# A change to a kernel

A Trainium2 kernel in raw Bass. Each change is traced through the code before it is run; then its result is given, and at the end why.

## The inputs

From the reference program:

~~~python
D_MODEL = 1024
BATCH = 1
SEQ = 512
DEPTH = 1
DEC_BATCH = 8
DEC_SEQ = 4
PAST_LEN = 2048
PAGE_SIZE = 128
MIX_WIDTH = D_MODEL
GROUP_WIDTH = MIX_WIDTH // 4
CONV_W = 4
MOBA_HEADS = 4
MOBA_DH = GROUP_WIDTH // MOBA_HEADS
MOBA_BLOCK = 256
MOBA_TOPK = 3
MOBA_QBLOCK = 128
SSM_HEADS = 4
SSM_HEADDIM = GROUP_WIDTH // SSM_HEADS
SSM_GROUPS = 2
SSM_DSTATE = 128
SSM_CHUNK = 128
SSM_CONV_DIM = GROUP_WIDTH + 2 * SSM_GROUPS * SSM_DSTATE
HGRN_HEADS = 4
HGRN_DK = GROUP_WIDTH // HGRN_HEADS
HGRN_DV = GROUP_WIDTH // HGRN_HEADS
GDN_HEADS = 4
GDN_DK = GROUP_WIDTH // GDN_HEADS
GDN_DV = GROUP_WIDTH // GDN_HEADS
GDN_CONV_DIM = 3 * GROUP_WIDTH
LIN_CHUNK = 64
N_MEM = 256
X_HEADS = 4
X_DH = D_MODEL // X_HEADS
FFN_HIDDEN = -(-8 * D_MODEL // (3 * 256)) * 256
IN_COLS = sum(IN_SIZES)
kernel_name = 'hybrid_moba_ssd_hgrn2_gdn_decoder_step'
~~~

The reference program's inputs, by name, type and shape:

~~~text
x_prompt: float32 [1, 512, 1024]
x_sample: float32 [8, 4, 1024]
mem_prompt: float32 [1, 256, 1024]
cache_moba_k: float32 [1, 160, 128, 4, 64]
cache_moba_v: float32 [1, 160, 128, 4, 64]
page_table: int32 [8, 16]
cache_mem_k: float32 [1, 8, 256, 4, 256]
cache_mem_v: float32 [1, 8, 256, 4, 256]
state_ssm_conv: float32 [1, 8, 3, 768]
state_ssm: float32 [1, 8, 4, 64, 128]
state_hgrn: float32 [1, 8, 4, 64, 64]
state_gdn_conv: float32 [1, 8, 3, 768]
state_gdn: float32 [1, 8, 4, 64, 64]
n_mix_pre: float32 [1, 1024]
n_mix_post: float32 [1, 1024]
w_in: float32 [1, 1024, 3852]
w_out: float32 [1, 1024, 1024]
ssm_conv_w: float32 [1, 4, 768]
ssm_conv_b: float32 [1, 768]
ssm_dt_bias: float32 [1, 4]
ssm_a_log: float32 [1, 4]
ssm_d: float32 [1, 4]
ssm_norm: float32 [1, 256]
hgrn_lb_raw: float32 [1, 256]
hgrn_norm: float32 [1, 64]
gdn_conv_w: float32 [1, 4, 768]
gdn_a_log: float32 [1, 4]
gdn_dt_bias: float32 [1, 4]
gdn_norm: float32 [1, 64]
n_x_pre: float32 [1, 1024]
n_x_post: float32 [1, 1024]
mem_norm: float32 [1, 1024]
w_xq: float32 [1, 1024, 1024]
w_xkv: float32 [1, 1024, 2048]
w_xo: float32 [1, 1024, 1024]
n_f_pre: float32 [1, 1024]
n_f_post: float32 [1, 1024]
w_gu: float32 [1, 1024, 5632]
w_down: float32 [1, 2816, 1024]
~~~

## The kernel

This version passes the check below. Parts that the changes do not touch are left out, as marked.

~~~python
from contextlib import ExitStack
import concourse.bass as bass
from concourse import mybir
F32 = mybir.dt.float32
F32R = mybir.dt.float32r
I32 = mybir.dt.int32
ALU = mybir.AluOpType
ACT = mybir.ActivationFunctionType
AXX = mybir.AxisListType.X
P = 128
D = 1024
KD = D // P
SEQ = 512
NB, TS = 8, 4
NS = NB * TS
T = SEQ + NS
HT = T // 2
GW = D // 4
H = 4
DH = GW // H
PAGE, NPAGE = 128, 16
MOBA_BLOCK = 256
NBLK = PAGE * NPAGE // MOBA_BLOCK
PAST = PAGE * NPAGE
# ... lines 25 to 30 left out
SCALE = DH ** -0.5
XSCALE = XDH ** -0.5
SLOPE = [2.0 ** (-8.0 * (h + 1) / H) for h in range(H)]
C_MQ, C_MK, C_MV, C_Z, C_XBC, C_HQ, C_HF, C_HI, C_HG, C_GQKV, C_GZ = 0, 2, 4, 6, 8, 14, 16, 18, 20, 22, 28
# ... lines 35 to 37 left out
TILES = [(i * P, P, 7) for i in range(SEQ // P)] + [(SEQ, NS, 2)]
# ... lines 39 to 42 left out
def build(nc, a, o):
# ... lines 44 to 47 left out
    def S(name):
        if name not in sems:
            sems[name] = ctx.enter_context(nc.semaphore(name))
        return sems[name]
    with ctx:
        def sb(name, shape, dt=F32):
            return ctx.enter_context(nc.sbuf_tensor(name, shape, dt))
        def sb2(name, shape):
            at = (nc.sbuf_base + 31) // 32 * 32
            return sb(name, shape), nc.alloc_sbuf_tensor_at(name + "_parts", shape, F32R, offset=at)
        XT = sb("XT", [P, KD, T])
        XN, XN_R = sb2("XN", [P, KD * T])
        OM, OM_R = sb2("OM", [P, KD, T])
        PROJ, PROJ_R = sb2("PROJ", [P, NPROJ * T])
        NW, NH, WSZ = 3, 3, 8 * P
        W = sb("W", [P, NW * WSZ])
# ... lines 64 to 70 stand in the diff
        PTAB = sb("PTAB", [1, P], I32)
        PS = [ctx.enter_context(nc.psum_tensor(f"PS{i}", [P, 2, 512], F32)) for i in range(4)]
        def bank(i):
            return PS[i // 2][:, i % 2, :]
        def pair(i):
            return PS[i][:, :, 0:HT]
        def carve(buf, at, *shape):
            n = 1
            for s in shape:
                n *= s
            v = buf[:, at:at + n]
            if len(shape) == 2:
                v = v.rearrange("p (a b) -> p a b", b=shape[1])
            elif len(shape) == 3:
                v = v.rearrange("p (a b c) -> p a b c", b=shape[1], c=shape[2])
            return v
        class Carver:
            def __init__(self, buf, at=0, size=None):
                self.buf, self.at = buf, at
            def __call__(self, *shape):
                v = carve(self.buf, self.at, *shape)
                n = 1
                for s in shape:
                    n *= s
                self.at += n
                assert self.at <= self.buf.shape[1], (self.at, self.buf.shape)
                return v
        proj = PROJ[:, :].rearrange("p (c t) -> p c t", t=T)
        xn = XN[:, :].rearrange("p (c t) -> p c t", t=T)
        c = Carver(CN)
# ... lines 101 to 114 left out
        sm = Carver(SM, NROWS)
# ... lines 116 to 146 left out
        def raw_chunk(n):
            return W[:, n % NW * WSZ:n % NW * WSZ + chunks[n][1] * chunks[n][2]]
        def load_chunks(eng, n0, n1):
            for n in range(n0, n1):
                src, nk, ncol, _, _ = chunks[n]
# ... lines 152 to 156 left out
        def split_hi(s, upto, end=None):
            for n in range(parts_made["hi"], min(upto, len(chunks) if end is None else end)):
                _, nk, ncol, _, _ = chunks[n]
                s.wait_ge(S(f"weights_in{n % NW}"), 16 * (n // NW + 1))
                if n >= NH:
                    s.wait_ge(S(chunks[n - NH][3]), chunks[n - NH][4])
                nc.scalar.activation(W_HI[:, n % NH, 0:nk * ncol], raw_chunk(n), ACT.Copy)\
                    .then_inc(S("weights_hi"), 1)
                parts_made["hi"] = n + 1
        def split_lo(g, upto):
            for n in range(parts_made["lo"], min(upto, len(chunks))):
                _, nk, ncol, _, _ = chunks[n]
                g.wait_ge(S("weights_hi"), n + 1)
                nc.gpsimd.tensor_tensor(W_LO[:, n % NH, 0:nk * ncol], raw_chunk(n),
                                        W_HI[:, n % NH, 0:nk * ncol].bitcast(F32), ALU.subtract).then_inc(S("weights_split"), 1)
                parts_made["lo"] = n + 1
        def weights(pe, n):
            _, nk, ncol, _, _ = chunks[n]
            pe.wait_ge(S("weights_split"), n + 1)
            return [b[:, n % NH, 0:nk * ncol].rearrange("p (k n) -> p k n", n=ncol) for b in (W_HI, W_LO)]
# ... lines 177 to 182 left out
        def tr(out, in_, k):
            return nc.tensor.transpose(out, in_, ident[0:k, 0:k])
# ... lines 185 to 187 left out
        def link(ins, e="v"):
            links[e] += 1
            ins.then_inc(S(chain_name[e]), 1)
            chain_eng[e].wait_ge(S(chain_name[e]), links[e])
        def after(eng, name):
            eng.wait_ge(S("stage_ended"), 3 * (STAGES.index(name) + 1))
        V, A, G = nc.vector, nc.scalar, nc.gpsimd
        cumtok = sm(NT, 8)
        rsq = sb("RSQ", [P, T])
        mp_dist = rsq[:, 0:SEQ]
# ... lines 198 to 207 left out
        rows_t = SC[0:H, 4 * T:8 * T].rearrange("p (c t) -> p c t", t=T)
        rows_d = OM[0:H, 2:4, :]
        rawc = carve(SC, 0, 4, T)
        cw_in = carve(SC, 16 * T, 12, 27)
        cw_out = OM[0:27, 0:3, :].rearrange("p a b -> p (a b)")[:, 0:12 * P]
        m = Carver(SC)
        kvs = m(2 * GW)
        kvtok = m(4, 2 * GW)
        mp_s = m(4, SEQ)
        mp_pt = OM[:, 2:4, 0:SEQ]
# ... lines 218 to 224 stand in the diff
        ms_kown = m(2, NS)
        ms_gate = m(8)
        ms_gt = m(8, 8)
        ms_eq = m(8, 8)
# ... lines 229 to 234 stand in the diff
        ms_qp = m(2, NB, 32)
        ms_o = ms_qp.rearrange("p a b c -> p a (b c)")
        ms_vown = m(2 * P)
        ms_pown = m(P)
        ms_rowtmp = sm(NS)
        mr = sm(1)
        tr_ = sm(1)
        g8 = sm(NB)
        cr = sm(1)
        ltm = sm(8, 8)
        xc = proj[:, C_XBC:C_XBC + 6, :]
# ... lines 246 to 248 left out
        m = Carver(SC, NS)
# ... lines 250 to 258 left out
        s_g = carve(SC, 8528, 2 * P), carve(SC, 8528 + 2 * P, 2 * P)
        s_h0 = carve(XN, 4 * T, NB, 2, P)
        s_dec = sm(2, NB)
        m = Carver(SC)
        h_b = proj[:, C_HF:C_HF + 2, :]
# ... lines 264 to 269 left out
        m = Carver(SC)
# ... lines 271 to 282 left out
        g_norm = XN[0:H, 1216:1216 + T], SC[0:H, 8528:8528 + T]
        m = Carver(XN, 4 * T)
# ... lines 285 to 289 left out
        memt = carve(SC, 0, KD, MEM)
        memn = carve(SC, KD * MEM, KD, MEM)
# ... lines 292 to 295 left out
        m = Carver(SC)
        cx_s = m(4, MEM)
        cx_pt = m(2, 2, SEQ)
# ... lines 299 to 302 left out
        cx_o = carve(SC, 0, 2, D)
        cx_qp = carve(XN, 0, KD, NB, 32)
        cx_slots = [carve(PROJ, 6 * D + KD * T, 2 * D), carve(PROJ, 8 * D + KD * T, 2 * D), carve(SC, 9200 - 2 * D, 2 * D),
# ... lines 306 to 309 left out
        f_g = carve(SC, 14 * T, 2, T)
# ... lines 311 to 314 left out
        def pages_sem(n):
            return S(f"pages{n % NPG}_in"), 64 * (n // NPG + 1)
        def load_pages(eng, quarters):
            for n in quarters:
# ... lines 319 to 322 left out
                m_ = n - NPG
                if 0 <= m_ < 32:
                    eng.wait_ge(S("satt_turned"), 2 * m_ + 2)
                elif m_ >= 32:
# ... lines 327 to 329 left out
                for i in range(4):
                    eng.dma_start(pages[:, n % NPG, i, :],
# ... lines 332 to 334 left out
        def _(sp):
            def ld(dst, src, name):
                sp.dma_start(dst, src).then_inc(S(name), 16)
# ... lines 338 to 366 left out
            load_pages(sp, [n for n in range(NPG) if issuer(n) == "sync"])
            sp.dma_start(s_h0, a["state_ssm"][0].rearrange("b (c e) q n -> (e q) b c n", e=2)).then_inc(S("state_in"), 16)
            sp.wait_ge(S("kv_out"), NT)
            for kv in range(2):
                for i in range(4):
                    ld(o["moba_kp" if kv == 0 else "moba_vp"][0, 0].rearrange("s h d -> s (h d)")[i * P:(i + 1) * P, :],
                       kvtok[:, i, kv * GW:(kv + 1) * GW], "moba_kv_out")
                ld(o["moba_ks" if kv == 0 else "moba_vs"][0].rearrange("b t h d -> (b t) (h d)"),
                   kvs[0:NS, kv * GW:(kv + 1) * GW], "moba_kv_out")
            load_pages(sp, [n for n in range(NPG, 64) if issuer(n) == "sync"])
# ... lines 377 to 447 left out
        def g_prompt_table(g):
# ... lines 449 to 452 left out
            fill(mp_dist, [[-1, SEQ]], 384, 1, ALU.is_ge, NEG).then_inc(S("mp_table"), 1)
        def g_moba_tables(g):
# ... lines 455 to 469 left out
            G.tensor_copy(ms_bias[:, PAST:PAST + NS], ms_bias[:, PAST:PAST + NS].bitcast(I32)).then_inc(S("ms_tables"), 1)
        def tt(out, x, y, op):
            return V.tensor_tensor(out, x, y, op)
        def bc(ap, shape):
            return ap.to_broadcast(shape)
# ... lines 475 to 494 left out
        def root_scalar(s, n):
            SUMS["s"] += 1
            s.wait_ge(S("norm_sum"), SUMS["s"])
            A.activation(rsq[:, 0:n].rearrange("p (j t) -> p j t", j=2), PS[0][:, :, 0:n // 2], ACT.Sqrt,
                         bias=eps, scale=1.0 / D).then_inc(S("norm_root"), 1)
        def scale_vector(v, src, n, gain, dst, add=None, parts=None):
# ... lines 501 to 503 left out
            for k in range(KD):
# ... lines 505 to 509 left out
                else:
                    link(last)
                    tt(add[:, k, :], add[:, k, :], dst[:, k, :], ALU.add).then_inc(S("residual"), 1)
# ... lines 513 to 521 left out
        INPUTS = {
# ... lines 523 to 530 left out
        def part_hi(s, name, k):
            x, hi, _ = INPUTS[name]
# ... lines 533 to 535 left out
        def part_lo(v, name, k):
            x, hi, lo = INPUTS[name]
            v.wait_ge(S("part_hi"), IN_BEFORE[name] + k + 1)
            tt(lo(k), x(k), hi(k).bitcast(F32), ALU.subtract).then_inc(S("part_lo"), 1)
# ... lines 540 to 545 left out
        def operand(name, k, cols):
            _, hi, lo = INPUTS[name]
# ... lines 548 to 593 left out
        def gemm_scalar(s, name, ntile, dst):
            def even(i):
                A.activation(halves(dst(i)), pair(i % 4), ACT.Copy).then_inc(S("gemm_out_s"), 1)
            gemm_loop_scalar(s, name, ntile, even)
        def gemm_vector(v, name, ntile, dst):
            for i in range(1, ntile, 2):
                v.wait_ge(S("gemm_mm"), GEMM_MM[name] + i + 1)
                V.tensor_copy(halves(dst(i)), pair(i % 4)).then_inc(S("gemm_out_v"), 1)
# ... lines 602 to 613 left out
        def params_tensor(pe):
            pe.wait_ge(S("params_in"), 16 * 34)
            tr(bank(2)[:, 0:NROWS], rows_in[0:NROWS, :], NROWS).then_inc(S("turned"), 1)
# ... lines 617 to 632 left out
        def params_scalar(s):
            s.wait_ge(S("turned"), 11)
            scopy(ups[:, :, :, 0:3], bank(4)[:, 0:288].rearrange("p (c b w) -> p c b w", b=NB, w=3)).then_inc(S("turned_out_s"), 1)
# ... lines 636 to 643 left out
        def scopy(o_, i_):
            return A.activation(o_, i_, ACT.Copy)
# ... lines 646 to 685 left out
        def kv_tensor(pe):
            for i, (t0, w, _) in enumerate(TILES):
                for k in range(4):
                    last = tr(bank(i)[0:w, k * P:(k + 1) * P], proj[:, C_MK + k, t0:t0 + w], P)
                last.then_inc(S("kv_turned"), 1)
        def kv_vector(v):
            for i, (t0, w, _) in enumerate(TILES):
                v.wait_ge(S("kv_turned"), i + 1)
                dst = kvtok[:, i, :] if i < 4 else kvs[0:NS, :]
                V.tensor_copy(dst, bank(i)[0:w, :]).then_inc(S("kv_out"), 1)
        def mp_scores(pe, j):
# ... lines 697 to 699 left out
            r = slice((h % 2) * 64, (h % 2) * 64 + 64)
            nk = (i + 1) * P
            mm(bank(j % 2)[:, 0:nk], proj[r, C_MQ + h // 2, i * P:(i + 1) * P], proj[r, C_MK + h // 2, 0:nk], True, True)\
                .then_inc(S("att_scores"), 1)
        def mp_turn(pe, j):
# ... lines 705 to 708 left out
            for k in range(i + 1):
                last = tr(bank(2 + j % 2)[:, k * P:(k + 1) * P], mp_s[:, j % 4, k * P:(k + 1) * P], P)
            last.then_inc(S("att_turned"), 1)
        def mp_pv(pe, j):
# ... lines 713 to 716 left out
            for k in range(i + 1):
                last = mm(bank(4)[(h % 2) * 64:(h % 2) * 64 + 64, (h // 2) * P:(h // 2 + 1) * P],
                          kvtok[:, k, GW + h * DH:GW + (h + 1) * DH], mp_pt[:, j % 2, k * P:(k + 1) * P], k == 0, k == i)
# ... lines 720 to 736 left out
        def moba_prompt_vector(v):
# ... lines 738 to 741 left out
            def first_(j):
# ... lines 743 to 747 left out
                V.scalar_tensor_tensor(mp_s[:, j % 4, 0:nk], bank(j % 2)[:, 0:nk], SCALE / SLOPE[h], mp_dist[:, SEQ - nk:SEQ],
                                       ALU.mult, ALU.add).then_inc(S("mp_biased"), 1)
                v.wait_ge(S("mp_biased"), j + 1)
                link(V.tensor_reduce(mp_stat[:, 0, j:j + 1], mp_s[:, j % 4, 0:nk], AXX, ALU.max, negate=True))
                V.tensor_scalar(mp_stat[:, 0, j:j + 1], mp_stat[:, 0, j:j + 1], SLOPE[h], None, ALU.mult).then_inc(S("att_max"), 1)
            def second(j):
                nk = (j // H + 1) * P
                v.wait_ge(S("att_exp"), j + 1)
                link(V.reciprocal(mp_stat[:, 2, j:j + 1], mp_stat[:, 1, j:j + 1]))
# ... lines 757 to 774 left out
        def moba_prompt_scalar(s):
            yield
            s.wait_ge(S("conv_states_out"), 16 * 4)
            def ex(j):
                nk = (j // H + 1) * P
                s.wait_ge(S("att_max"), j + 1)
                A.activation(mp_s[:, j % 4, 0:nk], mp_s[:, j % 4, 0:nk], ACT.Exp, bias=mp_stat[:, 0, j:j + 1], scale=SLOPE[j % H],
                             accum_out=mp_stat[:, 1, j:j + 1]).then_inc(S("att_exp"), 1)
# ... lines 783 to 794 left out
        def moba_sample_tensor(pe):
            def turn(j):
# ... lines 797 to 801 left out
                for i in range(4):
                    last = tr(bank(5 + j % 2)[:, i * P:(i + 1) * P], pages[:, n % NPG, i, c_ * P:(c_ + 1) * P], P)
                last.then_inc(S("satt_turned"), 1)
            def score(j):
# ... lines 806 to 808 left out
                if j % 16 == 0:
                    pe.wait_ge(S("ms_scores_out"), j // 16 + 1)
# ... lines 811 to 823 left out
                    turn(j)
                yield
            for _ in range(4):
                yield
            pe.wait_ge(S("satt_exp"), 1)
            for i in range(4):
                if i >= 2:
                    pe.wait_ge(S("satt_pt_out"), i - 1)
                for k in range(4):
                    last = tr(bank(5 + i % 2)[:, k * P:(k + 1) * P], ms_s[:, (4 * i + k) * P:(4 * i + k + 1) * P], P)
# ... lines 834 to 840 stand in the diff
                mm(bank(7)[:, e * GW:(e + 1) * GW], ms_pown[0:NS, :], ms_vown[0:NS, :], e == 0, False)
            for n in range(32, 64):
                pg, e = divmod(n - 32, 2)
                pe.wait_ge(*pages_sem(n))
                for g_ in range(4):
                    r = slice(32 * g_, 32 * g_ + 32)
                    last = mm(bank(7)[r, e * GW:(e + 1) * GW], st_all[:, pg, r], pages[:, n % NPG, g_, :], False, pg == NPAGE - 1)
                last.then_inc(S("ms_values_used"), 1)
                yield
            yield
            pe.wait_ge(S("satt_o"), 1)
            pe.wait_ge(S("g_beta"), 6)
            pick = ident.rearrange("p (g e h t) -> p g e h t", e=2, h=H, t=TS)
            for e in range(2):
                for c_ in range(2):
                    for h2 in range(2):
                        last = mm(bank(5)[h2 * 64:h2 * 64 + 64, c_ * NS:(c_ + 1) * NS].rearrange("p (g e t) -> p g e t", e=2, t=TS)[:, :, e, :],
                                  ms_o[:, e, (2 * c_ + h2) * DH:(2 * c_ + h2 + 1) * DH], pick[:, :, e, 2 * c_ + h2, :], True, True)
            last.then_inc(S("satt_pv"), 1)
            yield
            yield
        def moba_rows_vector(v):
            v.wait_ge(S("ms_tables"), 1)
# ... lines 864 to 878 stand in the diff
            for h2 in range(2):
# ... lines 880 to 886 stand in the diff
            for e in range(2):
                last = V.tensor_copy(ms_qp.rearrange("p c (g e) r -> p c g e r", e=2)[:, :, :, e, 16 * e:16 * e + 16],
                                     ms_q.rearrange("p c (g e r) -> p c g e r", e=2, r=16)[:, :, :, e, :])
# ... lines 890 to 901 stand in the diff
            link(tt(ms_eq, gm, gn, ALU.is_equal))
            link(tt(ms_eq, ms_eq, ltm, ALU.mult))
# ... lines 904 to 932 stand in the diff
                    s.wait_ge(S("satt_turned"), j + 1)
                    if j >= 2:
                        s.wait_ge(S("satt_scored"), j - 1)
                    scopy(ms_kt[j % 2], bank(5 + j % 2)).then_inc(S("keys_turned_s"), 1)
                if j >= 2 and (j - 2) % 16 == 15:
                    s.wait_ge(S("satt_scored"), j - 1)
                    q = (j - 2) // 16
                    scopy(ms_s[:, q * 512:(q + 1) * 512], bank(7)).then_inc(S("ms_scores_out"), 1)
                yield
# ... lines 942 to 948 stand in the diff
                scopy(st_all[:, 4 * i:4 * i + 4, :], bank(5 + i % 2).rearrange("p (n k) -> p n k", k=P)).then_inc(S("satt_pt_out"), 1)
                yield
            s.wait_ge(S("satt_pt"), 5)
            scopy(ms_pown[0:NS, :], bank(5)[0:NS, 0:P]).then_inc(S("satt_pt_out"), 1)
            yield
            for _ in range(32 + 3):
                yield
        def rows_vector(v):
            v.wait_ge(S("consts"), 2)
            e, u, d = rows_t[:, 0:2, :], rows_t[:, 2:4, :], rows_d
# ... lines 959 to 969 left out
            link(V.reciprocal(rows[:, 2, :], rows[:, 2, :]))
# ... lines 971 to 980 left out
            link(V.reciprocal(d, d))
# ... lines 982 to 991 left out
        def rows_scalar(s):
            s.wait_ge(S("raw_mm"), 1)
            A.activation(halves(rows[:, 2, :]), PS[3][32:32 + H, :, 0:HT], ACT.Exp, scale=-1.0).then_inc(S("raw_out_s"), 1)
            A.activation(head4[0:H, 4:5], head4[0:H, 0:1], ACT.Exp)
            A.activation(head4[0:H, 6:7], head4[0:H, 2:3], ACT.Exp).then_inc(S("weights_and_rates"), 1)
            yield
            s.wait_ge(S("rows_abs"), 1)
            A.activation(rows_t[:, 0:2, :], rows_t[:, 0:2, :], ACT.Exp, scale=-1.0).then_inc(S("rows_exp"), 1)
# ... lines 1000 to 1010 left out
        def rows_turn_tensor(pe):
# ... lines 1012 to 1015 left out
            for i, (t0, w, _) in enumerate(TILES):
                for m_, kind in enumerate((1, 3)):
                    last = tr(bank(6)[0:w, i * 8 + 4 * m_:i * 8 + 4 * m_ + 4], rows[:, kind, t0:t0 + w], H)
            last.then_inc(S("rows_turned"), 1)
            for c_ in range(12):
                last = tr(bank(c_ // 4)[0:27, (c_ % 4) * P:(c_ % 4 + 1) * P], cw_in[:, c_, :], P)
# ... lines 1022 to 1056 left out
        def unit_scalar(s):
# ... lines 1058 to 1066 left out
            for x in range(2):
                s.wait_ge(S("g_sum"), x + 1)
                for j in range(2):
                    last = A.activation(half(g_norm[x], j), two(5)[j][0:H, :], ACT.Ln, bias=eps[0:H, :])
# ... lines 1071 to 1076 left out
            for x in range(2):
                last = A.activation(g_norm[x], g_norm[x], ACT.Exp, scale=-0.5)
            last.then_inc(S("g_root"), 1)
            yield
            for _ in range(12):
                yield
        def unit_vector(v):
            for _ in range(5):
                yield
            for n in range(6):
# ... lines 1087 to 1089 left out
                for j in range(2):
                    if kind == 0:
                        last = V.scalar_tensor_tensor(half(gq[:, hp, :], j), half(gq[:, hp, :], j), SCALE, two(5)[j], ALU.mult, ALU.mult)
                    elif kind == 1:
# ... lines 1094 to 1100 left out
        def conv_vector(v, c_):
            m_, k = divmod(c_, 6)
            wrow = R_SCW if m_ == 0 else R_GCW
            src, dst = rawc[:, c_ % 4, :], proj[:, (C_XBC if m_ == 0 else C_GQKV) + k, :]
            win_ = ups[:, c_, :, :]
            link(V.tensor_copy(win_[:, :, 3:7], src[:, SEQ:T].rearrange("p (b t) -> p b t", t=TS)))
            V.tensor_copy(cw_in[:, c_, 0:3], src[:, SEQ - 3:SEQ])
            V.tensor_copy(cw_in[:, c_, 3:27].rearrange("p (b w) -> p b w", w=3), win_[:, :, 4:7])
            ds_ = dst[:, SEQ:T].rearrange("p (b t) -> p b t", t=TS)
            wt = [par(wrow + 6 * j + k) for j in range(4)]
            b_ = par(R_SCB + k) if m_ == 0 else 0.0
            V.tensor_scalar(dst[:, 0:SEQ], src[:, 0:SEQ], wt[3], b_, ALU.mult, ALU.add)
# ... lines 1113 to 1135 left out
        def ssm_tensor(pe):
            def pre(i):
                t0, w, _ = TILES[i]
                sl = slice(t0, t0 + w)
# ... lines 1140 to 1221 left out
        def ssm_vector(v):
            def prep_decays(i):
                t0, w, _ = TILES[i]
# ... lines 1225 to 1227 left out
            def prep_products(i):
                t0, w, _ = TILES[i]
                sl = slice(t0, t0 + w)
# ... lines 1231 to 1242 left out
                tt(xd3, tok[0:w, 0:256].rearrange("p (h d) -> p h d", d=DH),
                   bc(dl[0:w, :].rearrange("p (h o) -> p h o", o=1), (w, H, DH)), ALU.mult).then_inc(S("ssm_ready"), 1)
            v.wait_ge(S("moba_kv_out"), 16 * 10)
# ... lines 1246 to 1255 left out
            for i, (t0, w, _) in enumerate(TILES):
                sl = slice(t0, t0 + w)
# ... lines 1258 to 1272 left out
                V.tensor_copy(OM[:, 2:4, sl], bank(1 + q2)[:, 0:2 * w].rearrange("p (c l) -> p c l", l=w)).then_inc(S("ssm_y_out"), 1)
# ... lines 1274 to 1282 left out
                else:
                    tt(s_bm[0:NS].rearrange("p b g n -> p b (g n)"), bc(s_tok[q2][0:NS, 256:512].rearrange("p (o n) -> p o n", o=1), (NS, NB, 256)),
                       bc(ind[0:NS].rearrange("p (b o) -> p b o", o=1), (NS, NB, 256)), ALU.mult).then_inc(S("ssm_bm"), 1)
# ... lines 1286 to 1311 left out
        def ssm_scalar(s):
            def decays(i):
# ... lines 1314 to 1321 left out
                A.activation(M, M, ACT.Exp).then_inc(S("ssm_exp"), 1)
            for c_ in range(2):
                A.activation(proj[:, C_Z + c_, :], proj[:, C_Z + c_, :], ACT.Silu).then_inc(S("ssm_gate"), 1)
# ... lines 1325 to 1329 left out
            for i in range(NT):
# ... lines 1331 to 1334 left out
                else:
                    yield
                    s.wait_ge(S("ssm_final"), 1)
                    A.activation(s_dec, bank(2)[:, 0:16].rearrange("p (c b) -> p c b", b=NB), ACT.Exp).then_inc(S("ssm_dec_exp"), 1)
# ... lines 1339 to 1341 left out
            A.activation(halves(rsq[:, :]), pair(0), ACT.Sqrt, bias=eps, scale=1.0 / GW).then_inc(S("tail_root"), 1)
# ... lines 1343 to 1358 left out
        def tail_prep_scalar(s, run, b2, e1):
            A.activation(e1, b2, ACT.Exp).then_inc(S("tail_eb"), 1)
# ... lines 1361 to 1364 left out
            A.activation(e1, e1, ACT.Exp).then_inc(S("tail_ebd"), 1)
# ... lines 1366 to 1369 left out
        def tail_tensor(pe, run, att, kd, qe, vT, kbg, N):
            gdn = kbg is not None
            def turn(i):
                t0, w, _ = TILES[i]
                sl = slice(t0, t0 + w)
# ... lines 1375 to 1384 left out
            for i, (t0, w, _) in enumerate(TILES):
                sl = slice(t0, t0 + w)
# ... lines 1387 to 1448 left out
        def tail_vector(v, run, gdn, vT, qe, c_out, c_gate, rnorm):
            for i, (t0, w, _) in enumerate(TILES):
                sl = slice(t0, t0 + w)
# ... lines 1452 to 1455 left out
                if gdn and sample:
                    v.wait_ge(S("tail_w"), i)
                    tt(t_rt, vT[:, :, sl], bank(1)[:, 0:2 * w].rearrange("p (c l) -> p c l", l=w), ALU.subtract).then_inc(S("tail_rt"), 1)
# ... lines 1459 to 1518 left out
        def tail_scalar(s, run, qe, c_gate):
            s.wait_ge(S("tail_sum"), run + 2)
            for k in range(2):
                A.activation(halves(qe[:, k, :]), pair(k), ACT.Sqrt, bias=eps, scale=1.0 / DH).then_inc(S("tail_root"), 1)
# ... lines 1523 to 1527 left out
        def gate_scalar(s):
# ... lines 1529 to 1531 left out
            A.activation(h_d, h_d, ACT.Ln, bias=ones[:, 0:1]).then_inc(S("h_ln"), 1)
        def gate_vector(v, step):
# ... lines 1534 to 1541 left out
            else:
                link(V.tensor_scalar(h_k, h_k, 1.0, None, ALU.add))
                V.reciprocal(h_k, h_k).then_inc(S("h_k"), 1)
        def hgrn_vector(v):
# ... lines 1546 to 1548 left out
            for (lo, hi), nt, w, nl in lv_groups():
                def decays(j, n):
# ... lines 1551 to 1556 left out
                    tt(right(h_d), right(h_b), mid, ALU.subtract).then_inc(S("h_diff"), 1)
# ... lines 1558 to 1568 left out
                for j in range(nl):
# ... lines 1570 to 1574 left out
                    for i in range(nt):
                        v.wait_ge(S("h_lv_mm"), m_ + 1)
                        src = bank(m_ % 4)[0:w, 0:nm * w].rearrange("p (h l) -> p h l", l=w)
                        if j == 0:
                            tt(h_store(i, w), src, bc(level, (w, nm, w)), ALU.mult).then_inc(S("h_lv_out"), 1)
                        else:
                            v.wait_ge(S("h_lv_out"), m_ - nt + 1)
                            V.copy_predicated(h_store(i, w), bc(level, (w, nm, w)).bitcast(I32), src).then_inc(S("h_lv_out"), 1)
# ... lines 1583 to 1598 left out
        def hgrn_tensor(pe):
            pe.wait_ge(S("h_k"), 1)
            m_, n = 0, 0
            for (lo, hi), nt, w, nl in lv_groups():
                for j in range(nl):
                    if j:
                        pe.wait_ge(S("h_qk"), n + 1)
                    for i in range(nt):
# ... lines 1607 to 1609 left out
                        for n_ in range(4 if w == P else 2):
                            t_ = 2 * (i // 2) + n_ // 2 if w == P else 0
                            sl = slice(lo + t_ * w, lo + (t_ + 1) * w)
# ... lines 1613 to 1629 left out
        def hgrn_scalar(s):
            n = 0
            for (lo, hi), nt, w, nl in lv_groups():
                for j in range(nl):
                    if j + 1 < nl:
                        s.wait_ge(S("h_diff"), n + 1)
                        A.activation(h_d[:, :, lo:hi], h_d[:, :, lo:hi], ACT.Exp).then_inc(S("h_dec"), 1)
# ... lines 1637 to 1652 left out
        def gdn_vector(v):
# ... lines 1654 to 1669 left out
            for nt, i0, w, nl in ((4, 0, P, 7), (1, 4, NS, 2)):
                id3 = bc(ident[0:w, 0:w].rearrange("p (o l) -> p o l", o=1), (w, H, w))
                b3 = lambda q_: bank(q_)[0:w, 0:H * w].rearrange("p (h l) -> p h l", l=w)
                for j in range(1, nl + 1):
# ... lines 1674 to 1681 left out
                    for i in range(nt):
                        if j == 1:
# ... lines 1684 to 1686 left out
                            tt(gtile(g_T, i0 + i, w), id3, b3(i), ALU.subtract).then_inc(S("g_tn"), 1)
                        else:
# ... lines 1689 to 1692 left out
                            tt(gtile(g_N, i0 + i, w), gtile(g_N, i0 + i, w), b3(b_ + 1), ALU.subtract).then_inc(S("g_tn"), 1)
# ... lines 1694 to 1702 left out
        def gdn_scalar(s):
            for c_ in range(2):
                A.activation(proj[:, C_GZ + c_, :], proj[:, C_GZ + c_, :], ACT.Silu)
            for i, (t0, w, _) in enumerate(TILES):
                s.wait_ge(S("g_m"), i + 1)
                ex = hl(g_p1[:, i % 4, :], w)
                A.activation(ex, ex, ACT.Exp).then_inc(S("g_exp"), 1)
# ... lines 1710 to 1727 left out
        def gdn_tensor(pe):
            for i, (t0, w, _) in enumerate(TILES):
                sl = slice(t0, t0 + w)
# ... lines 1731 to 1824 left out
        def mem_scalar(s):
# ... lines 1826 to 1829 left out
            for n in range(8):
# ... lines 1831 to 1833 left out
                scopy(mkv[:, 0, n * 256:(n + 1) * 256], bank((2 * n) % 4)[:, 0:256]).then_inc(S("kvm_out_s"), 1)
# ... lines 1835 to 1867 left out
        def cross_prompt_vector(v):
# ... lines 1869 to 1876 left out
            def out_(h):
                v.wait_ge(S("att_pv"), 16 + h + 1)
                for ft in range(2):
                    V.tensor_copy(OM[:, 2 * h + ft, 0:SEQ], bank(4 + ft)).then_inc(S("att_out"), 1)
# ... lines 1881 to 1888 left out
        def cross_prompt_scalar(s):
            def ex(j):
# ... lines 1891 to 1893 left out
                A.activation(cx_s[:, j % 4, :], bank(j % 4)[:, 0:MEM], ACT.Exp, bias=cx_stat[:, 0, j:j + 1], scale=XSCALE,
                             accum_out=cx_stat[:, 1, j:j + 1]).then_inc(S("att_exp"), 1)
            ex(0)
            for j in range(16):
# ... lines 1898 to 1903 left out
                scopy(cx_pt[:, h % 2, :, i * P:(i + 1) * P], bank(6 + j % 2)[:, 0:2 * P].rearrange("p (k t) -> p k t", t=P))\
                    .then_inc(S("att_pt"), 1)
        def cross_sample_tensor(pe):
            def turn(q):
# ... lines 1908 to 1912 left out
                for kk in range(2):
                    for i in range(2):
                        last = tr(bank(q % 4)[:, (2 * kk + i) * P:(2 * kk + i + 1) * P],
                                  cx_slot(b)[:, i * D + (2 * x + kk) * P:i * D + (2 * x + kk + 1) * P], P)
                last.then_inc(S("satt_turned"), 1)
            def score(q):
                b, h = divmod(q, 4)
                pe.wait_ge(S("keys_turned_s" if q % 2 == 0 else "keys_turned_v"), (64 if q % 2 == 0 else 0) + q // 2 + 1)
                r = slice(32 * (b // 2), 32 * (b // 2) + 32)
# ... lines 1922 to 1934 left out
            for i in range(2):
                last = tr(bank(1)[:, i * P:(i + 1) * P], cx_ss[:, i * P:(i + 1) * P], P)
            last.then_inc(S("satt_pt"), 1)
            pe.wait_ge(S("satt_pt_out"), 5 + 1)
            for b in range(NB):
                pe.wait_ge(S(f"cx_ring{(8 + b) % 4}_in"), 16 * ((8 + b) // 4 + 1))
                r = slice(32 * (b // 2), 32 * (b // 2) + 32)
# ... lines 1942 to 1946 left out
            pick = ident.rearrange("p (g e h t) -> p g e h t", e=2, h=H, t=TS)
            for e in range(2):
                pe.wait_ge(S("satt_o" if e == 0 else "satt_exp"), 2 if e == 0 else 3)
                for k in range(KD):
                    last = mm(bank(0)[:, k * NS:(k + 1) * NS].rearrange("p (g e t) -> p g e t", e=2, t=TS)[:, :, e, :],
                              cx_o[:, e, k * P:(k + 1) * P], pick[:, :, e, k // 2, :], True, True)
            last.then_inc(S("satt_pv"), 1)
        def cross_sample_vector(v):
# ... lines 1955 to 1960 left out
            link(V.tensor_reduce(cx_stat[:, 0, 0:1], bank(4)[:, 0:MEM], AXX, ALU.max, negate=True))
            V.tensor_scalar(cx_stat[:, 0, 0:1], cx_stat[:, 0, 0:1], XSCALE, None, ALU.mult).then_inc(S("satt_max"), 1)
            v.wait_ge(S("satt_exp"), 1 + 1)
            link(V.reciprocal(cx_stat[:, 2, 0:1], cx_stat[:, 1, 0:1]))
            V.tensor_scalar(cx_ss, cx_ss, cx_stat[:, 2, 0:1], None, ALU.mult).then_inc(S("satt_probs"), 1)
            v.wait_ge(S("satt_pt"), 5 + 1)
            V.tensor_copy(cx_pts, bank(1)[:, 0:256].rearrange("p (i r) -> p i r", r=P)).then_inc(S("satt_pt_out"), 1)
            v.wait_ge(S("satt_pv"), 1 + NB)
            V.tensor_copy(cx_o[:, 0, :].rearrange("p (j n) -> p j n", j=2), PS[1][:, :, :]).then_inc(S("satt_o"), 1)
            v.wait_ge(S("satt_pv"), 1 + NB + 1)
            V.tensor_copy(OM[:, :, SEQ:T], bank(0)[:, 0:KD * NS].rearrange("p (k t) -> p k t", t=NS))
        def cross_sample_scalar(s):
            for q in range(0, 32, 2):
# ... lines 1974 to 1976 left out
                scopy(cx_kt[:, q % 4, :], bank(q % 4)).then_inc(S("keys_turned_s"), 1)
            s.wait_ge(S("satt_max"), 1 + 1)
            A.activation(cx_ss, bank(4)[:, 0:MEM], ACT.Exp, bias=cx_stat[:, 0, 0:1], scale=XSCALE,
                         accum_out=cx_stat[:, 1, 0:1]).then_inc(S("satt_exp"), 1)
            s.wait_ge(S("satt_pv"), 1 + NB)
            link(scopy(cx_o[:, 1, 0:512], bank(5)), "s")
            scopy(cx_o[:, 1, 512:1024], bank(6)).then_inc(S("satt_exp"), 1)
        def ff_tensor(pe):
            for t in range(KF):
                for gu in range(2):
# ... lines 1987 to 1990 left out
                    for k in range(KD):
                        if job == 0:
                            pe.wait_ge(S("part_lo"), IN_BEFORE["wgu"] + k + 1)
                        for j in range(2):
                            last = mm3(PS[job % 4][:, j, 0:HT], (wh[:, k, :], wl[:, k, :]),
                                       operand("wgu", k, slice(j * HT, (j + 1) * HT)), k == 0, k == KD - 1)
                    last.then_inc(S("ff_mm"), 1)
        def ff_scalar(s):
            for t in range(KF):
# ... lines 2000 to 2003 left out
                split_hi(s, first["wgu"] + 2 * t + 1 + NH)
# ... lines 2005 to 2007 left out
                split_hi(s, first["wgu"] + 2 * t + 2 + NH)
# ... lines 2009 to 2018 left out
        def result_tensor(pe):
            for job in range(10):
                i, hf = divmod(job, 2)
                t0, w, _ = TILES[i]
                if job >= 8:
                    pe.wait_ge(S("turned_out_v" if job % 2 == 0 else "turned_out_s"), (6 if job % 2 == 0 else 5) + 1)
                for k in range(4):
                    last = tr(bank(job % 8)[0:w, k * P:(k + 1) * P], XT[:, 4 * hf + k, t0:t0 + w], P)
# ... lines 2027 to 2038 left out
                f()
            eng.drain().then_inc(S("stage_ended"), 1)
        def mixer_lane(eng, prompt, ssm, hgrn):
            yield from prompt
            eng.drain().then_inc(S("stage_ended"), 1)
            yield
            after(eng, "moba_prompt")
            yield from ssm
            eng.drain().then_inc(S("stage_ended"), 1)
            yield
# ... lines 2049 to 2057 stand in the diff
                next(steps[lane])
            for lane in "mpu":
                assert next(steps[lane], None) is None
        xq_dst = lambda i: xq[:, i, :]
        nsq = carve(SC, 0, KD, T)
        @block.tensor
        def _(pe):
            stage(pe, "inputs", lambda: inputs_tensor(pe))
            stage(pe, "win", lambda: norm_tensor(pe, OM, T), lambda: params_tensor(pe), lambda: win_tensor(pe))
            stage(pe, "moba_prompt", lambda: lanes(mixer_lane(pe, moba_prompt_tensor(pe), ssm_tensor(pe), hgrn_tensor(pe)), moba_sample_tensor(pe), unit_tensor(pe)))
# ... lines 2068 to 2086 left out
        def _(v):
# ... lines 2088 to 2112 left out
        def _(s):
            stage(s, "inputs", lambda: inputs_evac("s", s, scopy, "turned_out_s", 1))
            stage(s, "win", lambda: squares_scalar(s, XT, OM), lambda: root_scalar(s, T),
                  lambda: small_hi(s), lambda: params_scalar(s), lambda: split_hi(s, 1),
                  lambda: parts_scalar(s, "win"), lambda: split_hi(s, NH), lambda: win_scalar(s))
# ... lines 2118 to 2139 left out
            stage(s, "result", lambda: result_evac(s, scopy, "turned_out_s", 1))
        @block.gpsimd
        def _(g):
            def st(dst, src, name):
                g.dma_start(dst, src).then_inc(S(name), 16)
# ... lines 2145 to 2154 left out
            load_pages(g, [n for n in range(NPG) if issuer(n) == "gpsimd"])
            g_moba_tables(g)
            load_pages(g, [n for n in range(NPG, 64) if issuer(n) == "gpsimd"])
            for run, n_ in enumerate(("hgrn", "gdn")):
# ... lines 2159 to 2162 left out
                split_lo(g, first["wkv"] + NH if run == 0 else first["wout"] + NH)
# ... lines 2164 to 2168 left out
            split_lo(g, first["wxo"] + NH)
            after(g, "wout")
            link(G.memset(cx_qp, 0.0), "g")
            for k in range(KD):
                for e in range(2):
                    at = 16 * e + 4 * (k // 2)
                    last = G.tensor_copy(cx_qp[:, k, :, at:at + TS].rearrange("p (g e) t -> p g e t", e=2)[:, :, e, :],
                                         xq[:, k, SEQ:T].rearrange("p (g e t) -> p g e t", e=2, t=TS)[:, :, e, :])
# ... lines 2177 to 2185 left out
            g.wait_ge(S("moba_kv_out"), 16 * 10)
# ... lines 2187 to 2221 left out
~~~

## The check

Each version is built for the chip and then run in the instruction-level simulator with its race detector on. The run must end, and the outputs must be finite and agree with the reference within bounds. A version can fail by a data race, a semaphore race, a deadlock, NaN or inf, wrong values, a read of memory that it has not written, or a refusal by the build. The simulator fills memory that was never written with NaN and refuses most reads of bytes that still belong to an earlier tile. The race detector takes semaphore waits and drains, with what follows from them, as order. Queue order serves between TensorE's matmuls and transposes, except in the row-tile case below; on another engine it does not order a compute instruction's write after an earlier compute instruction's read, whatever the distance. It also counts as data races, when nothing orders them, two engines on one PSUM bank and 32-partition quadrant, reads included; two matmuls from different row tiles of one tiling mode into one bank and quadrant; and two Pool instructions in which different Q7 cores both read or both write the same 16 partitions, the cores being counted from each operand's start partition. A wait on an engine's compute instruction covers its earlier compute instructions. Most reads of SBUF or PSUM bytes last written under another tensor's name are refused, padding included.

## Change 1, to the kernel above

~~~diff
--- before.py
+++ after.py
@@ -64,7 +64,7 @@
         at_hi = (nc.sbuf_base + 31) // 32 * 32
         W_HI = sb("W_HI", [P, NH, WSZ], F32R)
         W_LO = sb("W_LO", [P, NH, WSZ], F32R)
-        WS = nc.alloc_sbuf_tensor_at("W_scratch", [P, 2 * NH * WSZ + NS], F32, offset=at_hi)
+        WS = nc.alloc_sbuf_tensor_at("W_scratch", [P, 2 * NH * WSZ], F32, offset=at_hi)
         SC, SC_R = sb2("SC", [P, 9200])
         CN = sb("CN", [P, 2900])
         SM = sb("SM", [P, 400])
@@ -218,7 +218,7 @@
         mp_stat = m(3, 16)
         NPG = 4
         pages = carve(WS, 0, NPG, 4, 2 * P)
-        ms_s = carve(WS, NPG * 4 * 2 * P, PAST + NS)
+        ms_s = carve(WS, NPG * 4 * 2 * P, PAST)
         ms_bias = carve(XN, 0, PAST + NS)
         m = Carver(SC, 8048)
         ms_q = m(2, P)
@@ -229,6 +229,11 @@
         ms_rank = m(8)
         ms_sel = m(8)
         ms_stat = m(4)
+        m = Carver(SC, 9080)
+        ms_own = m(NS)
+        ms_top = m(8)
+        ms_shift = m(8)
+        ms_sums = m(9)
         st_all = carve(PROJ, 0, NPAGE, P)
         ms_kt = [carve(PROJ, 4 * T + 512 * i, 512) for i in range(2)]
         m = Carver(W, 4 * T)
@@ -834,7 +839,7 @@
                 last.then_inc(S("satt_pt"), 1)
                 yield
             pe.wait_ge(S("satt_pt_out"), 3)
-            tr(bank(5)[0:NS, 0:P], ms_s[:, PAST:PAST + NS], P).then_inc(S("satt_pt"), 1)
+            tr(bank(5)[0:NS, 0:P], ms_own, P).then_inc(S("satt_pt"), 1)
             yield
             pe.wait_ge(S("satt_pt_out"), 5)
             for e in range(2):
@@ -864,15 +869,15 @@
             sg = ms_grp
             link(V.reduce_sum(mr, sg[:, 32:64], AXX))
             link(V.reduce_sum(tr_, sg[:, 64:96], AXX))
-            link(V.tensor_scalar(ms_bias[:, 0:PAST + NS], ms_bias[:, 0:PAST + NS], tr_, None, ALU.subtract))
             own = ms_bias[:, PAST:PAST + NS]
             ok = ms_rowtmp
-            link(V.tensor_scalar(ok, own, 0.0, None, ALU.is_le))
+            link(V.tensor_scalar(ok, own, tr_, None, ALU.is_le))
             link(tt(ok.rearrange("p (b t) -> p b t", t=TS), ok.rearrange("p (b t) -> p b t", t=TS),
                     bc(g8.rearrange("p (b t) -> p b t", t=1), (P, NB, TS)), ALU.mult))
             link(V.tensor_scalar(ok, ok, -1.0, -NEG, ALU.add, ALU.mult))
-            link(V.tensor_scalar(ms_bias[:, 0:PAST + NS], ms_bias[:, 0:PAST + NS], mr, None, ALU.mult))
-            link(tt(own, own, ok, ALU.add))
+            link(V.scalar_tensor_tensor(ok, own, mr, ok, ALU.mult, ALU.add))
+            v.wait_ge(S("ms_scores_out"), 1)
+            link(tt(ms_own, ms_own, ok, ALU.add))
         def moba_queries_vector(v):
             link(V.memset(ms_q, 0.0))
             link(V.memset(ms_qp, 0.0))
@@ -880,7 +885,7 @@
                 for c_ in range(2):
                     r = slice(h2 * 64, h2 * 64 + 64)
                     dst = ms_q[r, c_, :].rearrange("p (b g t) -> p b g t", g=4, t=TS)[:, :, 2 * c_ + h2, :]
-                    last = V.tensor_copy(dst, proj[r, C_MQ + c_, SEQ:T].rearrange("p (b t) -> p b t", t=TS))
+                    last = V.tensor_scalar(dst, proj[r, C_MQ + c_, SEQ:T].rearrange("p (b t) -> p b t", t=TS), SCALE, None, ALU.mult)
             link(last)
             V.tensor_copy(ms_kown, proj[:, C_MK:C_MK + 2, SEQ:T])
             V.tensor_copy(ms_vown[0:NS, :], kvs[0:NS, GW:2 * GW])
@@ -890,12 +895,20 @@
             last.then_inc(S("ms_q"), 1)
         def moba_sample_vector(v):
             yield
-            for _ in range(66):
-                yield
-            moba_rows_vector(v)
-            v.wait_ge(S("ms_scores_out"), 5)
-            s3 = ms_s[:, 0:PAST].rearrange("p (n k) -> p n k", k=MOBA_BLOCK)
-            link(V.tensor_reduce(ms_gate, s3, AXX, ALU.add))
+            s3 = ms_s.rearrange("p (n k) -> p n k", k=MOBA_BLOCK)
+            for j in range(69):
+                q, x = (j - 2) // 16 - 1, (j - 2) % 16
+                if j == 8:
+                    moba_rows_vector(v)
+                if q >= 0 and x == 0:
+                    v.wait_ge(S("ms_scores_out"), q + 2)
+                    link(V.tensor_reduce(ms_gate[:, 2 * q:2 * q + 2], s3[:, 2 * q:2 * q + 2, :], AXX, ALU.add))
+                elif q >= 0 and x == 1:
+                    sl = slice(q * 512, (q + 1) * 512)
+                    link(V.scalar_tensor_tensor(ms_s[:, sl], ms_bias[:, sl], mr, ms_s[:, sl], ALU.mult, ALU.add))
+                elif q >= 0 and x == 2:
+                    link(V.tensor_reduce(ms_top[:, 2 * q:2 * q + 2], s3[:, 2 * q:2 * q + 2, :], AXX, ALU.max))
+                yield
             gm = bc(ms_gate.rearrange("p (o m) -> p o m", o=1), (P, 8, 8))
             gn = bc(ms_gate.rearrange("p (n o) -> p n o", o=1), (P, 8, 8))
             link(tt(ms_gt, gm, gn, ALU.is_gt))
@@ -904,29 +917,28 @@
             link(tt(ms_gt, ms_gt, ms_eq, ALU.add))
             link(V.tensor_reduce(ms_rank, ms_gt, AXX, ALU.add))
             link(V.tensor_scalar(ms_sel, ms_rank, 2.5, NEG, ALU.is_gt, ALU.mult))
-            yield
-            link(V.scalar_tensor_tensor(ms_s[:, :], ms_s[:, :], SCALE, ms_bias[:, :], ALU.mult, ALU.add))
-            yield
-            link(tt(s3, s3, bc(ms_sel.rearrange("p (n o) -> p n o", o=1), (P, 8, MOBA_BLOCK)), ALU.add))
-            yield
-            V.tensor_reduce(ms_stat[:, 0:1], ms_s[:, :], AXX, ALU.max, negate=True).then_inc(S("satt_max"), 1)
+            link(tt(ms_top, ms_top, ms_sel, ALU.add))
+            link(V.tensor_reduce(ms_stat[:, 0:1], ms_top, AXX, ALU.max))
+            link(V.tensor_reduce(ms_stat[:, 1:2], ms_own, AXX, ALU.max))
+            link(V.tensor_reduce(ms_stat[:, 2:3], ms_stat[:, 0:2], AXX, ALU.max, negate=True))
+            V.tensor_scalar(ms_shift, ms_sel, ms_stat[:, 2:3], None, ALU.add).then_inc(S("satt_max"), 1)
             yield
             for _ in range(5 + 32):
                 yield
             v.wait_ge(S("satt_exp"), 1)
-            link(V.reciprocal(ms_stat[:, 2:3], ms_stat[:, 1:2]))
+            link(V.tensor_reduce(ms_stat[:, 0:1], ms_sums, AXX, ALU.add))
+            link(V.reciprocal(ms_stat[:, 3:4], ms_stat[:, 0:1]))
             v.wait_ge(S("ms_values_used"), 32)
-            link(V.tensor_scalar(ms_o[:, 0, :], bank(7)[:, 0:GW], ms_stat[:, 2:3], None, ALU.mult))
-            V.tensor_scalar(ms_o[:, 1, :], bank(7)[:, GW:2 * GW], ms_stat[:, 2:3], None, ALU.mult).then_inc(S("satt_o"), 1)
+            link(V.tensor_scalar(ms_o[:, 0, :], bank(7)[:, 0:GW], ms_stat[:, 3:4], None, ALU.mult))
+            V.tensor_scalar(ms_o[:, 1, :], bank(7)[:, GW:2 * GW], ms_stat[:, 3:4], None, ALU.mult).then_inc(S("satt_o"), 1)
             yield
             yield
             v.wait_ge(S("satt_pv"), 1)
             V.tensor_copy(OM[:, 0:2, SEQ:T], bank(5)[:, 0:2 * NS].rearrange("p (c t) -> p c t", t=NS))
             yield
         def moba_sample_scalar(s):
-            s.wait_ge(S("moba_kv_out"), 16 * 10)
             s.wait_ge(S("satt_rows"), 1)
-            scopy(ms_s[:, PAST:PAST + NS], bank(7)[:, 0:NS]).then_inc(S("ms_scores_out"), 1)
+            scopy(ms_own, bank(7)[:, 0:NS]).then_inc(S("ms_scores_out"), 1)
             yield
             for j in range(66):
                 if j < 64:
@@ -942,7 +954,10 @@
             for _ in range(3):
                 yield
             s.wait_ge(S("satt_max"), 1)
-            A.activation(ms_s[:, :], ms_s[:, :], ACT.Exp, bias=ms_stat[:, 0:1], accum_out=ms_stat[:, 1:2]).then_inc(S("satt_exp"), 1)
+            for n in range(8):
+                sl = slice(n * MOBA_BLOCK, (n + 1) * MOBA_BLOCK)
+                A.activation(ms_s[:, sl], ms_s[:, sl], ACT.Exp, bias=ms_shift[:, n:n + 1], accum_out=ms_sums[:, n:n + 1])
+            A.activation(ms_own, ms_own, ACT.Exp, bias=ms_stat[:, 2:3], accum_out=ms_sums[:, 8:9]).then_inc(S("satt_exp"), 1)
             yield
             for i in range(4):
                 s.wait_ge(S("satt_pt"), i + 1)
@@ -2049,9 +2064,9 @@
             after(eng, "ssm")
             yield from hgrn
         LANES = "m".join(["", "ppppp"] + ["pp", "pp", "ppp", "pp"] * 4 + ["ppp", "pppp"]
-                         + ["ppp"] * 3 + ["pp"] * 5 + ["p"] * 9 + ["pp"] * 3
-                         + ["pp"] * 2 + ["ppu"] * 6 + ["pu"] * 3
-                         + ["ppu", "ppu"] + ["pu"] * 3 + ["u"] * 3 + ["p", "p", "p", ""]) + "m"
+                         + ["ppp"] * 3 + ["pp"] * 5 + ["p"] * 12
+                         + ["p"] * 2 + ["ppu"] * 2 + ["pu"] * 7
+                         + ["ppu"] * 6 + ["pu"] * 2 + ["pp", "p", "p", "p"]) + "m"
         def lanes(main, pages_, unit):
             steps = {"m": main, "p": pages_, "u": unit}
             for lane in LANES:
~~~

### Trace

1. Hunks in order.
 - `WS` shrinks to `2*NH*WSZ`; `ms_s` shrinks to `PAST` columns.
 - `Carver(SC, 9080)` adds `ms_own`, `ms_top`, `ms_shift` and `ms_sums`.
 - The own-block transpose into bank 5 reads `ms_own`.
 - `moba_rows_vector` drops two passes over `ms_bias`, compares with `tr_`, waits `ms_scores_out` 1 and adds into `ms_own`.
 - `ms_q` is written already multiplied by `SCALE`.
 - `moba_sample_vector` handles 512-column pieces inside a 69-trip loop; the max goes through `ms_top`, `ms_stat` and `ms_shift`.
 - The scalar lane loses its `moba_kv_out` wait and writes `ms_own`.
 - One Exp becomes nine, with sums in `ms_sums`.
 - `LANES` is rearranged.

2. Space. `WS` holds 2*3*1024 = 6144 words. `pages` takes 4*4*256 = 4096, and `ms_s` takes 4096..6144, ending exactly at the end. In SC, 9080+32 = 9112, then 9120, 9128 and 9137, below 9200.

3. Do other SC views reach 9080? `s_g` ends at 8528+512 = 9040, `g_norm[1]` at 8528+544 = 9072, and `cw_in` at 8704+324 = 9028. The old view from 8048 gives `ms_q` to 8304, `ms_kown` to 8368, `ms_gate` to 8376, `ms_gt` to 8440, `ms_eq` to 8504, `ms_rank` to 8512, `ms_sel` to 8520 and `ms_stat` to 8524. The carved lists of the SSM and HGRN parts are left out. They grow linearly from the bottom and run while `ms_stat` at 8520 is live, so a list reaching 9080 would already cross it. `cx_slots` at 7152 up belong to the cross part and would cross `ms_stat` as well. No overlap is shown.

4. Names and first writes. `ms_own` is written by `scopy(ms_own, bank(7)[:, 0:NS])`, `ms_top` by the reduces at x == 2, `ms_shift` by the final `tensor_scalar`, and `ms_sums` by nine `accum_out` columns 0..8. All are written and read under SC. `ms_s` is filled by four copies under `W_scratch`. Every byte has a writer before its reader.

5. Piece schedule. The scalar lane raises `ms_scores_out` to 1 in call 1. In the loop, `(j-2) % 16 == 15` holds at j = 17, 33, 49 and 65, giving 2, 3, 4 and 5 in calls 19, 35, 51 and 67. The vector body j runs in call j+2, after the leading yield. For j = 0, q = -1-1 = -2, so nothing happens. At j = 18, q = 0 and x = 0: wait for 2, in call 20. At j = 34 the wait is for 3, at 50 for 4, and at 66 for 5 in call 68. j = 67 and 68 finish the last piece. Each wait follows its increment in lane order.

6. Does the earlier call of `moba_rows_vector` (j = 8, call 10) stall? It waits `ms_tables` and `ms_scores_out` 1. Pool issues its first page loads, builds the tables, and only then issues its later page loads. The waits inside the table routine are left out, but the printed position puts it ahead of Pool's later pages. `ms_scores_out` 1 depends on `satt_rows` from the own-score matmul in the first call. No cycle is visible.

7. Races on the pieces. For piece q the scalar copy writes columns q*512..q*512+511, and the vector then reads them after the semaphore. The gate reduce is linked before the in-place `scalar_tensor_tensor`, which is linked before the max reduce. While piece q is altered, Scalar writes piece q+1, which is disjoint. Tensor touches `ms_s` only after `satt_exp`. Closed by the three `link` calls.

8. Arithmetic. `SCALE` is 64**-0.5 = 0.125, a power of two, so block sums keep their order and ties. `ms_qp` is copied from `ms_q`, so past scores carry the factor; own scores come from the same query side. The old bias was (b - tr)*mr; the new one is b*mr, both for past keys and for `scalar_tensor_tensor(ok, own, mr, ok, mult, add)`. The dropped tr*mr is one constant per row and cancels in softmax. `own <= tr_` equals `own - tr_ <= 0`. The mask is (ok-1)*(-NEG), which is NEG where forbidden and 0 elsewhere. `own` is no longer changed, and nothing printed reads it afterwards.

9. Max and sum. `ms_top` plus `ms_sel` sends unselected blocks to about NEG. `ms_stat[0]` is the past max and `ms_stat[1]` the own max; `ms_stat[2]` is the negated max of both. `ms_shift[n]` = sel[n] - max, so unselected blocks give exp of a huge negative number, which is 0. The own block uses `ms_stat[:, 2:3]`. Nine sums are reduced to `ms_stat[0]` and the reciprocal goes to `ms_stat[3]`, which both `ms_o` lines read. Is an unlinked pair among the nine Exps a hazard? Their ranges and accumulator columns are disjoint, and the wait on the last covers the earlier ones. Two operands in SBUF all start at partition 0, so the Trainium skill's quadrant condition does not arise.

10. Lane counts. New p: 5+36+7+9+10+12+2+4+7+12+2+5 = 111. Vector yields: 1+69+1+37+2+1 = 111. Scalar yields: 1+66+3+1+4+1+35 = 111. u: 2+7+6+2 = 17, as before (6+3+2+3+3). Groups: 2+16+2+3+5+12+2+2+7+6+2+4 = 63; old, 63. The u calls sit in groups 43..59 both before and after, so unit against main does not move; only p moves.

11. Moved p against u. The first u follows p call 83. Scalar's last read of banks 5/6 before that is `ms_pown` in call 76. The PV matmul into bank 5 is in Tensor call 110, while the last u comes at p = 106. `g_norm[0]` at XN 1216..1759 overlaps `ms_bias`. The last read of `ms_bias` is vector call 69; Scalar waits `satt_max` in its call 71, ahead of every u write. Closed by that wait.

12. Cross-lane waits. Vector call 71 raises `satt_max`, Scalar call 71 waits for it, Tensor call 72 waits `satt_exp`, and Tensor values run in calls 77..108. Vector call 109 waits for 32 of them, Tensor call 110 waits `satt_o`, and vector call 111 waits `satt_pv`. Value steps now end later against main (call 104 in group 57, formerly 53). Page loads wait on `ms_values_used`, and Pool and Sync do other jobs afterwards. Whether main needs one of these between those groups is in left-out lines; none printed does.

13. The removed `s.wait_ge(S("moba_kv_out"), 16 * 10)`. It guarded the old tail of `ms_s`, which lay over SC 0..31, where `kvs` is a DMA source. `ms_own` is no longer there. Did it also guard later Scalar writes over `kvs` and `kvtok` (SC 0..2559) in the SSM part? Vector has its own wait, `v.wait_ge(S("moba_kv_out"), 16 * 10)`. The printed `A.activation(M, M, ACT.Exp)` works in place, so it needs earlier data. The start of `decays` and the evacuation lines are left out, so a Scalar write ordered only behind Tensor cannot be excluded. `s_dec` lies in SM. `ms_kt` at PROJ 4T overwrites V features read by the kv transposes; `satt_turned` comes from later Tensor work and covers them. No printed line fails.

14. Weighing. Counts, values, space and piece order close. The riskiest new access is the vector update of `ms_s` between Scalar copies, closed by `v.wait_ge(S("ms_scores_out"), q + 2)` with its links. The remaining risk is a data race from the removed DMA wait, then a stall through the moved page lane. The forecast is that it passes.

Verdict before the run: it passes the check (chance of passing: 69 in 100).

### Result

The version passed the check.

## Why change 1 passed

A near version read memory that it had not written, or went out of bounds:

~~~text
RuntimeError: Attempt to read data for sbuf tensor SC (id: 17) accessed memory that's partially uninitialized
~~~

From that version to this one:

~~~diff
--- before.py
+++ after.py
@@ -898,5 +898,5 @@
             s3 = ms_s.rearrange("p (n k) -> p n k", k=MOBA_BLOCK)
             for j in range(69):
-                q, x = (j - 3) // 16 - 1, (j - 3) % 16
+                q, x = (j - 2) // 16 - 1, (j - 2) % 16
                 if j == 8:
                     moba_rows_vector(v)
@@ -2066,5 +2066,5 @@
         LANES = "m".join(["", "ppppp"] + ["pp", "pp", "ppp", "pp"] * 4 + ["ppp", "pppp"]
                          + ["ppp"] * 3 + ["pp"] * 5 + ["p"] * 12
-                         + ["p"] * 2 + ["pu"] * 9
+                         + ["p"] * 2 + ["ppu"] * 2 + ["pu"] * 7
                          + ["ppu"] * 6 + ["pu"] * 2 + ["pp", "p", "p", "p"]) + "m"
         def lanes(main, pages_, unit):
~~~

The fragile place is the last 512-column piece. `for j in range(69)` ends at j = 68. With `q, x = (j - 2) // 16 - 1, (j - 2) % 16`, piece 3 gets x = 0, 1, 2 at j = 66, 67, 68, so its gate sum, bias and maximum are all issued, the gate sum after `ms_scores_out` reaches 5.

The near version used `j - 3`: piece 3 had x = 0 at 67 and x = 1 at 68, while x = 2 needed j = 69. `ms_top[:, 6:8]` (SC 9118..9119) was never written, yet `link(tt(ms_top, ms_top, ms_sel, ALU.add))` reads all eight columns. That fits "sbuf tensor SC ... partially uninitialized"; the message names no columns, but the loop count does. The deciding rule is the checker's: it refuses most reads of unwritten memory, this one on Vector among them.

The `LANES` lines differ too. The near string has 109 p steps, this one 111. The closing `next(steps[lane], None) is None` makes one more call and also accepts a yielded `None`, so the near Vector lane would stop at call 110 and never issue its call 111, the copy into `OM[:, 0:2, SEQ:T]`. That second fault was not run; the 111 steps here avoid it.

On a chip. No chip run of this version is shown, and a pass in the simulator leaves that open.

The trace in hindsight. The forecast was right. Step 5 decided it: j = 66 opens the last piece and 67 and 68 finish it; step 4 named a writer for every column of `ms_top`. Step 10's 111 steps in each pages lane also matter, and recount correctly. Step 3 inferred the extent of carved lists that are left out, step 6 rested on left-out waits of the table routine, step 12 on left-out main-lane waits, and step 13 left open Scalar writes after the removed `moba_kv_out` wait. The pass settles these four for the checker only.

To carry over. When a reduction is split into pieces inside a stepped loop, work out the trip that issues the last piece's last action against the loop bound, and count the lane string against the generator's yields, since an assert that accepts a yielded `None` hides a shortfall.
